# A change to a kernel

A Trainium2 kernel in raw Bass. Each change is traced through the code before it is run; then its result is given, and at the end why.

## The inputs

From the reference program:

~~~python
D_MODEL = 1024
BATCH = 1
SEQ = 1024
DEPTH = 1
DEC_BATCH = 1
DEC_SEQ = 64
PAST_LEN = 512
CHUNK = 64
Q_BLOCK = 128
H_FOX = 8
HD_FOX = 64
D_FOX = H_FOX * HD_FOX
D_CONV = 512
CONV_WIDTH = 31
CONV_STATE = CONV_WIDTH - 1
H_MEM = 4
HD_MEM = 128
D_MEM = H_MEM * HD_MEM
N_MEM = 256
N_BRANCH = 3
PEER_HEADS = 8
PEER_NKEYS = 128
PEER_N = PEER_NKEYS * PEER_NKEYS
PEER_DK = 256
PEER_TOPK = 16
PEER_TOK_BLOCK = 128
EPS = 1e-6
OFF_Q = 0
OFF_K = OFF_Q + D_FOX
OFF_V = OFF_K + D_FOX
OFF_F = OFF_V + D_FOX
OFF_GLU = OFF_F + H_FOX
OFF_MQ = OFF_GLU + 2 * D_CONV
OFF_G = OFF_MQ + D_MEM
IN_COLS = OFF_G + N_BRANCH * D_MODEL
kernel_name = 'fox_conformer_memory_peer_stream_step'
_drawn_inputs = setup_inputs
def setup_inputs(seed: int = 0) -> dict:
    key = jax.random.key(seed)
    ks = iter(jax.random.split(key, 40))
    def nrm(shape, scale):
        return jax.random.normal(next(ks), shape, jnp.float32) * scale
    def gain(shape):
        return 1.0 + nrm(shape, 0.05)
    L = DEPTH
    return {
        'x_prompt': nrm((BATCH, SEQ, D_MODEL), 1.0),
        'x_sample': nrm((DEC_BATCH, DEC_SEQ, D_MODEL), 1.0),
        'mem_prompt': nrm((BATCH, N_MEM, D_MODEL), 1.0),
        'cache_fox_k': nrm((L, DEC_BATCH, PAST_LEN, H_FOX, HD_FOX), 1.0),
        'cache_fox_v': nrm((L, DEC_BATCH, PAST_LEN, H_FOX, HD_FOX), 1.0),
        'cache_fox_logf': jax.nn.log_sigmoid(2.5 + nrm((L, DEC_BATCH, PAST_LEN, H_FOX), 0.5)),
        'cache_conv': nrm((L, DEC_BATCH, CONV_STATE, D_CONV), 0.5),
        'cache_mem_k': nrm((L, DEC_BATCH, N_MEM, H_MEM, HD_MEM), 1.0),
        'cache_mem_v': nrm((L, DEC_BATCH, N_MEM, H_MEM, HD_MEM), 1.0),
        'norm1_w': gain((L, D_MODEL)),
        'w_in': nrm((L, D_MODEL, IN_COLS), D_MODEL ** -0.5),
        'b_forget': 2.5 + nrm((L, H_FOX), 0.5),
        'fox_q_norm': gain((L, HD_FOX)),
        'fox_k_norm': gain((L, HD_FOX)),
        'w_fox_o': nrm((L, D_FOX, D_MODEL), D_FOX ** -0.5),
        'w_dw': nrm((L, CONV_WIDTH, D_CONV), CONV_WIDTH ** -0.5),
        'b_dw': nrm((L, D_CONV), 0.02),
        'conv_ln_w': gain((L, D_CONV)),
        'conv_ln_b': nrm((L, D_CONV), 0.02),
        'w_conv_o': nrm((L, D_CONV, D_MODEL), D_CONV ** -0.5),
        'mem_norm_w': gain((L, D_MODEL)),
        'w_mem_kv': nrm((L, D_MODEL, 2 * D_MEM), D_MODEL ** -0.5),
        'mem_q_norm': gain((L, HD_MEM)),
        'mem_k_norm': gain((L, HD_MEM)),
        'w_mem_o': nrm((L, D_MEM, D_MODEL), D_MEM ** -0.5),
        'w_out': nrm((L, D_MODEL, D_MODEL), D_MODEL ** -0.5),
        'norm2_w': gain((L, D_MODEL)),
        'peer_w_q': nrm((L, D_MODEL, PEER_HEADS * PEER_DK), D_MODEL ** -0.5),
        'peer_keys1': nrm((L, PEER_HEADS, PEER_NKEYS, PEER_DK // 2), (PEER_DK // 2) ** -0.5),
        'peer_keys2': nrm((L, PEER_HEADS, PEER_NKEYS, PEER_DK // 2), (PEER_DK // 2) ** -0.5),
        'peer_u': nrm((L, PEER_N, D_MODEL), D_MODEL ** -0.5),
        'peer_v': nrm((L, PEER_N, D_MODEL), 0.3),
    }
def setup_inputs(seed=0):
    import zlib
    import numpy as np
    out = dict(_drawn_inputs(seed))
    spreads = {}
    factors = {'cache_fox_logf': 21.532,
     'fox_q_norm': 4.113,
     'b_dw': 2.803,
     'conv_ln_b': 4.258,
     'mem_q_norm': 7.335}
    for name, (base, spread) in spreads.items():
        noise = np.random.default_rng([zlib.crc32(name.encode()), seed]).standard_normal(out[name].shape)
        drawn = base * np.exp(spread * noise) if base else spread * noise
        out[name] = __import__('jax').numpy.asarray(drawn.astype(out[name].dtype))
    for name, factor in factors.items():
        out[name] = (out[name] * factor).astype(out[name].dtype)
    return out
~~~

## The kernel

This version passes the check below. Parts that the changes do not touch are left out, as marked.

~~~python
from contextlib import ExitStack
import concourse.bass as bass
from concourse import mybir
F32 = mybir.dt.float32
F32R = mybir.dt.float32r
U32 = mybir.dt.uint32
ALU = mybir.AluOpType
ACT = mybir.ActivationFunctionType
AX = mybir.AxisListType.X
P = 128
D = 1024
KC = D // P
SEQ = 1024
NT = SEQ // P
SAM = 64
SAMPLE = NT
PAST = 512
TOK = SEQ + P
HF, DF = 8, 64
HM, DM = 4, 128
# ... lines 21 to 25 left out
NH, NK, TOPK = 8, 128, 16
# ... lines 27 to 29 left out
C_GLU = 3 * HF * DF + HF
# ... lines 31 to 33 left out
S0 = 1
BANK = 512
CONV_OUT = SEQ + HIST + SAM
class Chain:
    def __init__(self, eng, sem):
        self.eng, self.sem, self.n = eng, sem, 0
# ... lines 40 to 50 left out
class Phase:
# ... lines 52 to 63 left out
    def sem(self, name, start=S0):
        sem = self.nc.alloc_semaphore(name=f"{self.tag}_{name}")
        if start:
            self.started.append(sem)
        return sem
    def start(self):
        engines = (self.nc.sync, self.nc.gpsimd, self.nc.scalar, self.nc.tensor, self.nc.vector)
        for k, sem in enumerate(self.started):
# ... lines 72 to 85 left out
TILE_ROWS = [P] * NT + [SAM]
SPANS = ((0, BANK), (BANK, BANK), (SEQ, SAM))
IN_CHUNKS = ("g0", "mk", "g1", "mv", "ga", "gb", "g2", "g3", "g4", "v", "g5", "q", "k", "mq")
NORMS = {"mk": DM, "q": DF, "k": DF, "mq": DM}
# ... lines 90 to 93 left out
SCORE_ROWS = DF + DECAY_ROWS
DECAY_STORES = 24
class Group:
    def __init__(self, chunk, at, j=0):
        self.chunk, self.at, self.j = chunk, at, j
        self.kind = ("norm" if chunk in NORMS else "copy" if chunk in ("v", "mv") else chunk if chunk in ("ga", "gb", "f") else "gate")
        self.rows = P if chunk in ("mk", "mv") else TILE_ROWS[at] if self.kind in ("norm", "copy", "gate") else P
def front_groups():
# ... lines 102 to 111 left out
    for i, g in enumerate(groups):
        g.i = i
        before = groups[:i]
        g.norm = sum(o.kind == "norm" for o in before)
        g.by_act = sum(o.kind in ("copy", "gate") for o in before)
        g.kept = sum(o.kind in ("copy", "gate", "ga", "gb") for o in before)
        g.span = sum(o.kind == "gb" for o in before)
    return groups
def front(nc, io, scr, c, first_head):
    groups = front_groups()
    NB, XS, MEMS = 4, NT + 1 + NMEM // P, NMEM // P
    first = {name: next(g.i for g in groups if g.chunk == name) for name in IN_CHUNKS + ("f",)}
    last = {name: max(g.i for g in groups if g.chunk == name) for name in IN_CHUNKS + ("f",)}
    column = {"q": 0, "k": HF * DF, "v": 2 * HF * DF, "ga": C_GLU, "gb": C_GLU + DC, "mq": C_MQ}
    column.update({f"g{n}": C_G + n * BANK for n in range(GATES // BANK)})
    ROW_RING = 3
    with Phase(nc, "front") as p:
        xh, xl = (p.sb(f"x_T_{n}", [P, KC, SEQ + SAM], F32R) for n in ("upper", "lower"))
# ... lines 130 to 138 left out
        aT = p.sb("conv_input_T", [P, CT, 2 * HIST + SEQ + SAM])
# ... lines 140 to 144 left out
        sums = p.sb("head_sums", [P, 2, BANK // DF])
# ... lines 146 to 152 left out
        pC, pT = p.banks("products", NB), p.banks("turned", 4)
        cached = p.sb("cached_rows", [P, CACHED_RING, BANK])
        logits, run = y[0:HF, 0, 0:SEQ + SAM], y[0:HF, 1, 0:SEQ + SAM]
        key_row = rows[0:HF].rearrange("p a n -> p (a n)")[:, 0:SEQ + SAM]
# ... lines 157 to 159 left out
        past_T, suffix, ones = (kept[0:HF, k, :] for k in range(ROW_RING))
# ... lines 161 to 189 left out
        k_p, v_p = by_rows("fox_k_prompt"), by_rows("fox_v_prompt")
        k_s, v_s = sample_rows("fox_k_sample"), sample_rows("fox_v_sample")
        def rows_of(xi):
            return TILE_ROWS[xi] if xi <= NT else P
        def turned_x(xi, part):
            if xi <= NT:
                return (xh if part == "upper" else xl)[:, :, xi * P:xi * P + TILE_ROWS[xi]]
            return (mh if part == "upper" else ml)[:, :, (xi - NT - 1) * P:(xi - NT) * P]
# ... lines 198 to 203 left out
        def stored(r, m):
            return sum(g.chunk in ("k", "mk") and g.norm % ROW_RING == r for g in norm_groups[:m])
# ... lines 206 to 208 left out
        def parts_until(ti):
            return sum(o < ti for o in in_parts)
        def turned_stores(ti, b):
            return sum(64 if o in in_parts else 32 for o in range(b, ti, 2))
        p.start()
        with nc.Block() as block:
            @block.sync
            def _(sp):
# ... lines 217 to 242 left out
                sp.dma_start(fw[:], io["w_in"][0, :, 3 * HF * DF:C_GLU].rearrange("(k p) n -> p k n", p=P)).then_inc(s_fw, 16)
# ... lines 244 to 246 left out
                def store(g):
                    if g.kind in ("copy", "gate"):
# ... lines 249 to 252 left out
                        elif g.chunk == "v":
                            dst = v_s if g.at == SAMPLE else v_p[g.at]
# ... lines 255 to 262 left out
                def store_turned(ti, dst, n, low=None):
                    sp.wait_ge(s_turnk, S0 + ti + 1)
                    if low is not None:
                        for k in range(2):
                            sp.dma_start(dst[k::2].rearrange("h d t -> d h t"), stage[k * DF:(k + 1) * DF, ti % 2, :, 0:n]).then_inc(s_tout[ti % 2], 16)
                        sp.wait_ge(s_low, S0 + parts_until(ti + 1))
                        for k in range(2):
                            sp.dma_start(low[k::2].rearrange("h d t -> d h t"), lower_of(ti)[k * DF:(k + 1) * DF, :, 0:n]).then_inc(s_tout[ti % 2], 16)
# ... lines 271 to 273 left out
                def store_norm_turned(g):
# ... lines 275 to 279 left out
                    elif g.chunk == "q":
                        low, dst = (scr["qT"][:, k * DF:(k + 1) * DF, t0:t0 + g.rows] for k in range(2))
                    else:
                        at = SEQ + PAST if g.at == SAMPLE else t0
                        dst, low = (scr["kT"][:, k * DF:(k + 1) * DF, at:at + g.rows] for k in range(2))
                    store_turned(turn_index[g.i], dst, g.rows, low)
                def store_past():
                    sp.wait_ge(s_pkey, S0 + 1)
                    for k, src in ((2, suffix), (3, past_T)):
                        sp.dma_start(scr["kT"][:, 2 * DF + k, SEQ:SEQ + PAST], src).then_inc(s_decout, 16)
                    for k in range(2):
                        for at in range(0, SEQ + PAST + SAM, BANK):
                            n = min(BANK, SEQ + PAST + SAM - at)
                            sp.dma_start(scr["kT"][:, 2 * DF + k, at:at + n], ones[:, 0:n]).then_inc(s_decout, 16)
                        for at, n in SPANS:
                            sp.dma_start(scr["qT"][:, 2 * DF + 2 + k, at:at + n], minus[:, 0:n]).then_inc(s_decout, 16)
                def store_decay():
                    sp.wait_ge(s_krow, S0 + 1)
                    for k, src in ((0, key_row), (1, run)):
                        sp.dma_start(scr["kT"][:, 2 * DF + 2 + k, 0:SEQ], src[:, 0:SEQ]).then_inc(s_decout, 16)
                        sp.dma_start(scr["kT"][:, 2 * DF + 2 + k, SEQ + PAST:SEQ + PAST + SAM], src[:, SEQ:]).then_inc(s_decout, 16)
                        sp.dma_start(scr["qT"][:, 2 * DF + k, 0:SEQ + SAM], src).then_inc(s_decout, 16)
                    sp.wait_ge(s_lrows, S0 + 1)
                    sp.dma_start(io["fox_logf_prompt"][0, 0].rearrange("(t p) h -> p t h", p=P), logf[:, 0:NT, :]).then_inc(s_decout, 16)
                    sp.dma_start(io["fox_logf_sample"][0, 0], logf[0:SAM, NT, :]).then_inc(s_decout, 16)
# ... lines 305 to 312 left out
                for g in groups:
                    ci = IN_CHUNKS.index(g.chunk) if g.kind != "f" else 0
                    if g.i == first[g.chunk] and 0 < ci < len(IN_CHUNKS) - 1:
                        load_w(ci + 1)
                    if g.i == first["gb"]:
# ... lines 318 to 329 left out
                    i = g.i - first["ga"] - 1
                    if 0 <= i < PAST // P:
                        store_turned(MEMS + i, scr["kT"][:, 0:DF, SEQ + i * P:SEQ + (i + 1) * P], P,
                                     scr["kT"][:, DF:2 * DF, SEQ + i * P:SEQ + (i + 1) * P])
# ... lines 334 to 350 left out
                for b in range(ROW_RING):
                    sp.wait_ge(s_nout[b], S0 + 16 * stored(b, len(norm_groups)))
                    sp.wait_ge(s_kout[b], S0 + 16 * sum(g.kind in ("copy", "gate") and g.by_act % ROW_RING == b for g in groups))
# ... lines 354 to 380 left out
            def _(pe):
# ... lines 382 to 384 left out
                def turn_x(xi):
# ... lines 386 to 389 left out
                    for k in range(KC):
                        ins = pe.transpose(pT[:, 2 * (xi % 2) + k // 4, k % 4 * P:k % 4 * P + n], x[xi % 2][0:n, k * P:(k + 1) * P], c.ident[0:n, 0:n])
# ... lines 392 to 402 left out
                def group(g):
# ... lines 404 to 410 left out
                    for k in range(KC):
                        if g.i == first[g.chunk] and g.kind != "f":
                            pe.wait_ge(s_wl, S0 + KC * ci + k + 1)
                        for m, (xpart, part) in enumerate((("upper", "upper"), ("upper", "lower"), ("lower", "upper"))):
                            xs = xh if xpart == "upper" else xl
                            if g.kind in ("ga", "gb", "f"):
                                t0, n = SPANS[g.at]
                                w = (fh if part == "upper" else fl)[:, k, :] if g.kind == "f" else \
                                    (wh if part == "upper" else wl)[b][:, k, g.j * P:(g.j + 1) * P]
                                out = pC[0:HF if g.kind == "f" else P, bank, 0:n]
                                ins = pe.matmul(out, w, xs[:, k, t0:t0 + n], start=(k == 0 and m == 0), stop=(k == KC - 1 and m == 2))
                            else:
                                xi = NT + 1 + g.at if g.chunk in ("mk", "mv") else g.at
                                xs = turned_x(xi, xpart)
                                ins = pe.matmul(pC[0:g.rows, bank, :], xs[:, k, :], (wh if part == "upper" else wl)[b][:, k, :],
                                                start=(k == 0 and m == 0), stop=(k == KC - 1 and m == 2))
                    ins.then_inc(s_group, 1)
                def turn_norm(g):
# ... lines 429 to 433 left out
                    for h in range(CT):
                        ins = pe.transpose(pT[:, turned_of(ti), h * P:h * P + g.rows], rows[0:g.rows, g.norm % ROW_RING, h * P:(h + 1) * P],
                                           c.ident[0:g.rows, 0:g.rows])
                    ins.then_inc(s_turn, 1)
                def turn_cached(i):
# ... lines 439 to 442 left out
                    for h in range(CT):
                        ins = pe.transpose(pT[:, turned_of(ti), h * P:(h + 1) * P], src[:, h * P:(h + 1) * P], c.ident[:])
# ... lines 445 to 452 left out
                for g in groups:
# ... lines 454 to 462 left out
                    if 0 <= g.i - first["ga"] < CACHED:
                        turn_cached(g.i - first["ga"])
                    if g.i == first["ga"]:
                        pe.wait_ge(s_past, S0 + 16)
                        for i in range(PAST // P):
                            ins = pe.transpose(pT[0:HF, 1, i * P:(i + 1) * P], past[:, i, :], c.ident[:])
                        ins.then_inc(s_pturn, 1)
                    if g.i == last["gb"]:
                        pe.wait_ge(s_logf, S0 + 1)
                        for t in range(NT + 1):
                            n = TILE_ROWS[t]
                            ins = pe.transpose(pT[0:n, 3, t * HF:(t + 1) * HF], logits[:, t * P:t * P + n], c.ident[0:HF, 0:HF])
                        ins.then_inc(s_lturn, 1)
                    if g.i == first["g2"] + 1:
# ... lines 477 to 479 left out
                        for e, at in enumerate((HIST + SEQ - HIST, 2 * HIST + SEQ + SAM - HIST)):
                            for j in range(CT):
                                ins = pe.transpose(pT[0:HIST, 1 + 2 * e, j * P:(j + 1) * P], aT[:, j, at:at + HIST], c.ident[:])
# ... lines 483 to 486 left out
            def _(act):
# ... lines 488 to 494 left out
                def upper(xi):
# ... lines 496 to 502 left out
                    for k in range(KC):
                        ins = act.activation(turned_x(xi, "upper")[:, k, :], pT[:, 2 * (xi % 2) + k // 4, k % 4 * P:k % 4 * P + n], ACT.Copy,
# ... lines 505 to 508 left out
                def take(g):
# ... lines 510 to 519 left out
                    elif g.kind in ("copy", "gate"):
                        r = g.by_act
                        if g.i == first["g2"]:
# ... lines 523 to 543 left out
                def keep_turned(ti, n):
# ... lines 545 to 548 left out
                    act.activation(dst.bitcast(F32R) if ti in in_parts else dst, pT[:, turned_of(ti), :].rearrange("p (h t) -> p h t", t=P)[:, :, 0:n], ACT.Copy)\
# ... lines 550 to 556 left out
                for g in groups:
# ... lines 558 to 560 left out
                    if 0 <= g.i - first["ga"] - 1 < CACHED:
                        keep_turned(MEMS + g.i - first["ga"] - 1, P)
# ... lines 563 to 568 left out
            def _(dve):
# ... lines 570 to 578 left out
                def lower(xi):
# ... lines 580 to 582 left out
                    for k in range(KC):
                        ins = dve.scalar_tensor_tensor(turned_x(xi, "lower")[:, k, :], pT[:, 2 * (xi % 2) + k // 4, k % 4 * P:k % 4 * P + n],
# ... lines 585 to 588 left out
                def take(g):
                    if g.kind == "norm":
# ... lines 591 to 595 left out
                        dve.tensor_reduce(sums[0:g.rows, m % 2, 0:H], heads(squares[0:g.rows, :]), AX, ALU.add).then_inc(s_ss, 1)
# ... lines 597 to 610 left out
                    elif g.kind == "f":
                        t0, n = SPANS[g.at]
                        dve.wait_ge(s_group, S0 + g.i + 1)
                        dve.tensor_scalar(logits[:, t0:t0 + n], pC[0:HF, g.i % NB, 0:n], bias[:, 0:1], None, ALU.add).then_inc(s_fgt, 1)
# ... lines 615 to 620 left out
                def lower_turned(ti, n):
# ... lines 622 to 624 left out
                    dve.tensor_tensor(lower_of(ti)[:, :, 0:n], pT[:, turned_of(ti), :].rearrange("p (h t) -> p h t", t=P)[:, :, 0:n],
                                      stage[:, ti % 2, :, 0:n], ALU.subtract).then_inc(s_low, 1)
                def past_keys():
                    dve.wait_ge(s_pturn, S0 + 1)
                    for r in range(ROW_RING):
                        dve.wait_ge(s_kout[r], S0 + 16 * sum(g.kind in ("copy", "gate") and g.by_act % ROW_RING == r for g in groups[:first["ga"]]))
                    s.step(dve.memset(zeros, 0.0))
                    s.step(dve.memset(ones, 1.0))
                    s.step(dve.memset(minus, -1.0))
                    s.link(dve.tensor_copy(past_T, pT[0:HF, 1, :][:, ::-1]))
                    s.link(dve.tensor_tensor_scan(suffix, past_T, zeros[:, 0:PAST], 0.0, ALU.add, ALU.add))
# ... lines 636 to 639 left out
                def decay():
# ... lines 641 to 649 left out
                    s.step(dve.tensor_tensor_scan(run[:, 0:SEQ], logits[:, 0:SEQ], zeros, 0.0, ALU.add, ALU.add))
                    s.link(dve.tensor_tensor_scan(run[:, SEQ:], logits[:, SEQ:], zeros[:, 0:SAM], 0.0, ALU.add, ALU.add))
# ... lines 652 to 654 left out
                def logf_rows():
                    dve.wait_ge(s_lturn, S0 + 1)
                    s.step(dve.tensor_copy(logf[:, 0:NT, :], pT[:, 3, 0:NT * HF].rearrange("p (t h) -> p t h", h=HF)))
                    s.wait()
                    dve.tensor_copy(logf[0:SAM, NT, :], pT[0:SAM, 3, NT * HF:(NT + 1) * HF]).then_inc(s_lrows, 1)
                def conv_ends():
                    dve.wait_ge(s_eturn, S0 + 1)
                    s.step(dve.tensor_copy(ends[:, 0, :], pT[0:HIST, 1, :]))
                    s.wait()
                    dve.tensor_copy(ends[:, 1, :], pT[0:HIST, 3, :]).then_inc(s_ends, 1)
                def conv():
# ... lines 666 to 668 left out
                    for j in range(CT):
# ... lines 670 to 672 left out
                        t.link(dve.tensor_scalar(yj, a[:, 0:CONV_OUT], taps[:, j, 0:1], c.vec[:, V_BDW + j:V_BDW + j + 1], ALU.mult, ALU.add))
                        for k in range(1, CW):
                            ins = dve.scalar_tensor_tensor(yj, a[:, k:k + CONV_OUT], taps[:, j, k:k + 1], yj, ALU.mult, ALU.add)
# ... lines 676 to 694 left out
                for g in groups[first["mk"]:first["g1"]]:
# ... lines 696 to 703 left out
                for g in groups[first["ga"]:first["gb"]]:
                    take(g)
                decay()
                for g in groups[first["gb"]:last["gb"] + 1]:
# ... lines 708 to 711 left out
                for g in groups[first["q"]:]:
# ... lines 713 to 717 left out
def load_head(sp, scr, head, h, sem):
    qT, kT, q2, k2 = head
    sp.dma_start(qT[:], scr["qT"][h, 0:2 * DF, 0:SEQ + SAM]).then_inc(sem, 16)
    for k in range(2):
        sp.dma_start(kT[k * DF:(k + 1) * DF, :], scr["kT"][h, 0:DF, 0:SEQ + PAST + SAM]).then_inc(sem, 16)
    sp.dma_start(q2[0:SCORE_ROWS, :], scr["qT"][h, DF:DF + SCORE_ROWS, 0:SEQ + SAM]).then_inc(sem, 16)
    sp.dma_start(k2[0:SCORE_ROWS, :], scr["kT"][h, DF:DF + SCORE_ROWS, 0:SEQ + PAST + SAM]).then_inc(sem, 16)
# ... lines 725 to 729 left out
class Unit:
    def __init__(self, n):
        self.n, self.head, self.tile = n, n // (NT + 1), n % (NT + 1)
        self.fox = n < FOX_UNITS
        self.h = self.head if self.fox else self.head - HF
# ... lines 735 to 738 left out
        if self.fox:
            self.k_at, self.keys = (SEQ, PAST + SAM) if sample else (0, (self.tile + 1) * P)
            self.blocks = [(NT + j, P) for j in range(PAST // P)] + [(NT + PAST // P, SAM)] if sample else [(j, P) for j in range(self.tile + 1)]
        else:
            self.k_at, self.keys = NMEM * sample, NMEM
            self.blocks = [(NMEM // P * sample + j, P) for j in range(NMEM // P)]
        self.part = 2 if sample else self.tile // 4
        self.span = 3 * self.head + self.part
        self.col = 0 if sample else self.tile % 4 * P
        self.groups = [self.blocks[i:i + 4] for i in range(0, len(self.blocks), 4)]
        self.first, self.last = self.tile in (0, 4, SAMPLE), self.tile in (3, 7, SAMPLE)
        self.by_pool = not self.fox or self.tile % 2 == 1
class Span:
    def __init__(self, units):
        u = units[-1]
        self.n, self.fox, self.h, self.b, self.head, self.part = u.span, u.fox, u.h, u.b, u.head, u.part
        self.at, self.cols = units[0].q_at, sum(v.rows for v in units)
        self.blocks = [(vt, keys, units[j - 4 * self.part].col if self.fox and self.part < 2 and j > 4 * self.part else 0)
                       for j, (vt, keys) in enumerate(u.blocks)]
        self.groups = sum(len(v.groups) for v in units)
def attention_plan():
    units = [Unit(n) for n in range(UNITS)]
    step = -FOX_AHEAD
    for u in units:
        step = max(step, u.n - (FOX_AHEAD if u.fox else MEM_AHEAD))
        u.step, u.col_at = step, u.n % COLUMNS
        if u.fox:
            at = 2 * (u.head + (u.tile % 4) // 2 if u.tile < 4 else u.head + u.tile) % 4
            u.banks = [at + u.tile % 2] if u.tile < 4 else [at, at + 1]
        else:
            u.banks = [u.n % 4]
        u.slot, u.at = (u.n % PROBS, 0) if u.fox else (u.n // 2 % PROBS, u.n % 2 * BANK)
        before = units[:u.n]
        u.banks_after = max([o.n + 1 for o in before if set(o.banks) & set(u.banks)], default=0)
        u.probs_after = max([o.n + 1 for o in before if o.slot == u.slot and (o.fox or u.fox or o.at == u.at)], default=0)
    count = 0
    for u in units:
        u.group = [count + k for k in range(len(u.groups))]
        count += len(u.groups)
    spans = [Span([u for u in units if u.span == s]) for s in range(3 * (HF + HM))]
    for s in spans:
        s.until = max(u.group[-1] for u in units if u.span == s.n) + 1
    return units, spans
def blocks_at(n, spans):
    head, tile = n // (NT + 1), n % (NT + 1)
    now = []
    if 4 <= tile < SAMPLE and 0 <= head < HF + HM:
        s = spans[3 * head]
        now.append((s, [b for b in range(len(s.blocks)) if b * 4 // len(s.blocks) == tile - 4]))
    for h, place in ((head, tile - SAMPLE), (head - 1, tile + 1)):
        if 0 <= h < HF + HM and 0 <= place < 4:
            s = spans[3 * h + 1]
            now.append((s, [b for b in range(len(s.blocks)) if b * 4 // len(s.blocks) == place]))
    if tile == 3 and head:
        s = spans[3 * head - 1]
        now.append((s, list(range(len(s.blocks)))))
    return now
class AttentionBuffers:
    def __init__(self, lent, tag="attn", first_head=None):
        def sb(name, shape, dt=F32):
            return lent.sb(f"{tag}_{name}", shape, dt)
        pairs = [(sb(f"q_T{b}", [P, SEQ + SAM]), sb(f"k_T{b}", [P, SEQ + PAST + SAM])) for b in range(2)]
        self.pT = [sb(f"probs_T{k}", shape) for k, shape in enumerate(([P, NT // 2, BANK], [P, NT, BANK], [P, PAST // P + 1, SAM]))]
        self.v = [sb(f"v{b}", [P, NT + PAST // P + 1, P]) for b in range(2)]
        self.probs = [sb(f"probs{k}", [P, 2 * BANK]) for k in range(PROBS)]
        self.heads = [pairs[b] + (sb(f"q_second{b}", [P, SEQ + SAM]), sb(f"k_second{b}", [P, SEQ + PAST + SAM])) for b in range(2)]
        if first_head:
            self.heads[0] = first_head
        self.top, self.total, self.inv = (sb(n, [P, COLUMNS]) for n in ("row_max", "row_sum", "row_scale"))
def attention(nc, io, scr, c, late):
    units, spans = attention_plan()
    n_past = PAST // P
    END = UNITS + 4
# ... lines 812 to 821 stand in the diff
        s_by_pool, s_sums, s_o = p.sem("scaled_by_pool"), p.sem("summed"), p.sem("out_kept")
        def by_pool(n):
            return sum(u.by_pool for u in units[:n])
        def scaled_wait(eng, n):
            if units[n - 1].by_pool:
                eng.wait_ge(s_by_pool, S0 + by_pool(n))
            else:
                eng.wait_ge(s_scaled, S0 + n - by_pool(n))
        def kept(count, engine):
            return (count + 1 - engine) // 2
        p.start()
        with nc.Block() as block:
            @block.sync
            def _(sp):
                v_p = io["fox_v_prompt"][0, 0].rearrange("(t p) h d -> h p t d", p=P)
                v_c = io["cache_fox_v"][0, 0].rearrange("(t p) h d -> h p t d", p=P)
                v_s = io["fox_v_sample"][0, 0].rearrange("t h d -> h t d")
                m_p = io["mem_v_prompt"][0, 0].rearrange("(t p) h d -> h p t d", p=P)
                m_c = io["cache_mem_v"][0, 0].rearrange("(t p) h d -> h p t d", p=P)
                def load(head):
                    b = head % 2
                    if head >= 2:
                        sp.wait_ge(s_scores, S0 + (NT + 1) * (head - 1))
                    if head == 0:
                        sp.sem_inc(s_in[b], 16 * HEAD_LOADS)
                    elif head < HF:
                        load_head(sp, scr, bufs.heads[b], head, s_in[b])
                    else:
                        h = head - HF
                        sp.dma_start(qT[b][:], scr["mqT"][h, :, 0:SEQ + SAM]).then_inc(s_in[b], 16)
                        sp.dma_start(kT[b][:, 0:NMEM], scr["mkT"][0, h]).then_inc(s_in[b], 16)
                        sp.dma_start(kT[b][:, NMEM:2 * NMEM], scr["mkT"][1, h]).then_inc(s_in[b], 16)
# ... lines 854 to 864 stand in the diff
                for head in range(HF + HM):
                    load(head)
                    if 2 <= head < 5:
                        late.w_branch[("fox", "mem", "conv")[head - 2]].load(sp)
                    if head == 5:
                        for name, dst in (("peer_keys1", late.h2), ("peer_keys2", late.x2[0])):
                            sp.dma_start(dst[:].rearrange("p (h d) -> p h d", h=NH), io[name][0].rearrange("h k d -> k h d")).then_inc(late.s_keys, 16)
                    if head == HF + 1:
                        for t in range(2):
                            sp.dma_start(late.y[t][:], scr["y"].rearrange("j p t -> p j t")[:, :, t * P:(t + 1) * P]).then_inc(late.s_yin[t], 16)
                        for r in range(2):
                            sp.dma_start(late.gates[r][:], scr["gates"][0, :, GATE_AT[r] * D:(GATE_AT[r] + 1) * D]).then_inc(late.s_gin[r], 16)
            def rows_of(u):
                return probs[u.slot][0:u.rows, u.at:u.at + u.keys]
            def scores_of(u):
# ... lines 880 to 887 stand in the diff
                        pool.wait_ge(s_inv, S0 + u.n + 1)
                        pool.tensor_scalar(rows_of(u), rows_of(u), inv[0:u.rows, k:k + 1], None, ALU.mult).then_inc(s_by_pool, 1)
            @block.tensor
            def _(pe):
                def scores(u):
                    loads = lambda head: 16 * sum(HEAD_LOADS if o < HF else 3 for o in range(head % 2, head + 1, 2))
                    q_cols = slice(u.q_at, u.q_at + u.rows)
                    if u.tile == 0:
                        pe.wait_ge(s_in[u.b], S0 + loads(u.head))
                    pe.wait_ge(s_exp, S0 + u.banks_after)
                    for at in range(0, u.keys, BANK):
                        n = min(BANK, u.keys - at)
                        bank = u.banks[at // BANK]
                        k_cols = slice(u.k_at + at, u.k_at + at + n)
                        if u.fox:
                            pe.matmul(S[0:u.rows, bank, 0:n], qT[u.b][:, q_cols].bitcast(F32R), kT[u.b][:, k_cols].bitcast(F32R), start=True, stop=False)
                            ins = pe.matmul(S[0:u.rows, bank, 0:n], q2[u.b][0:SCORE_ROWS, q_cols].bitcast(F32R),
                                            k2[u.b][0:SCORE_ROWS, k_cols].bitcast(F32R), start=False, stop=True)
                        else:
                            ins = pe.matmul(S[0:u.rows, bank, 0:n], qT[u.b][:, q_cols], kT[u.b][:, k_cols], start=True, stop=True)
                    ins.then_inc(s_scores, 1)
                def turn(u):
                    scaled_wait(pe, u.n + 1)
                    for g, blocks in zip(u.group, u.groups):
                        pe.wait_ge(s_kept[g % 2], S0 + g // 2)
                        for k, (vt, keys) in enumerate(blocks):
                            at = (vt - u.blocks[0][0]) * P
                            ins = pe.transpose(T[0:keys, g % 2, k * P:k * P + u.rows], probs[u.slot][0:u.rows, u.at + at:u.at + at + keys],
                                               c.ident[0:u.rows, 0:u.rows])
                        ins.then_inc(s_turn, 1)
                def sums(s, some):
                    if 0 in some:
                        for e in range(2):
                            pe.wait_ge(s_kept[e], S0 + kept(s.until, e))
                        pe.wait_ge(s_o, S0 + max(0, s.n - 1))
                        if s.part == 0:
# ... lines 924 to 931 stand in the diff
                    if 0 <= n < UNITS:
                        turn(units[n])
                    for u in units:
                        if u.step == n:
                            scores(u)
                    for s, some in blocks_at(n, spans):
                        sums(s, some)
            def keep(eng, copy, u, e):
                for k, (g, blocks) in enumerate(zip(u.group, u.groups)):
                    if g % 2 == e:
                        keys = blocks[0][1]
                        eng.wait_ge(s_turn, S0 + g + 1)
                        eng.wait_ge(s_sums, S0 + max(0, u.span - 2))
                        copy(pT[u.part][0:keys, 4 * k:4 * k + len(blocks), u.col:u.col + u.rows],
                             T[0:keys, e, :].rearrange("p (k t) -> p k t", t=P)[:, 0:len(blocks), 0:u.rows]).then_inc(s_kept[e], 1)
            @block.scalar
            def _(act):
                def exps(u):
                    k = u.col_at
                    act.wait_ge(s_max, S0 + u.n + 1)
                    if u.probs_after:
                        act.wait_ge(s_turn, S0 + units[u.probs_after - 1].group[-1] + 1)
                    act.wait_ge(s_inv, S0 + max(0, u.n - COLUMNS + 1))
                    act.activation(rows_of(u), scores_of(u), ACT.Exp, bias=top[0:u.rows, k:k + 1],
                                   accum_out=total[0:u.rows, k:k + 1]).then_inc(s_exp, 1)
                def scaled(u):
                    k = u.col_at
                    act.wait_ge(s_inv, S0 + u.n + 1)
                    act.activation(rows_of(u), rows_of(u), ACT.Copy, scale=inv[0:u.rows, k:k + 1]).then_inc(s_scaled, 1)
                for n in range(-FOX_AHEAD, UNITS):
                    for u in units:
                        if u.step + 1 == n and not u.by_pool:
                            scaled(u)
                    if n >= 0:
                        keep(act, lambda dst, src: act.activation(dst, src, ACT.Copy), units[n], 0)
                    for u in units:
                        if u.step == n:
                            exps(u)
            @block.vector
            def _(dve):
                def maxes(u):
                    k = u.col_at
                    dve.wait_ge(s_scores, S0 + u.n + 1)
                    dve.wait_ge(s_exp, S0 + max(0, u.n - COLUMNS + 1))
                    if u.fox:
                        own = scores_of(u)[:, u.keys - u.rows:u.keys]
                        dve.tensor_tensor(own, own, c.causal[0:u.rows, 0:u.rows], ALU.add).then_inc(s_masked, 1)
                        dve.wait_ge(s_masked, S0 + u.n + 1)
                    dve.tensor_reduce(top[0:u.rows, k:k + 1], scores_of(u), AX, ALU.max, negate=True).then_inc(s_max, 1)
                def row_scale(u):
                    k = u.col_at
                    dve.wait_ge(s_exp, S0 + u.n + 1)
# ... lines 984 to 994 stand in the diff
                    for u in units:
                        if u.step + 1 == n:
                            row_scale(u)
                    if 0 <= n < UNITS:
                        keep(dve, lambda dst, src: dve.tensor_copy(dst, src), units[n], 1)
                    for u in units:
                        if u.step == n:
                            maxes(u)
                    for s, some in blocks_at(n, spans):
                        if len(s.blocks) - 1 in some:
                            out(s)
U_RING, V_RING = 8, 8
GROUP = 4
COLS = 32
DIAGS = 8
HEADS_AHEAD = 4
V_LAG, V_LAG_LAST = 12, 5
STEPS = NH * TOPK * NT + NH * TOPK // 2
HEADS = NH * (NT + 1)
GATE_AT = (0, 2, 1)
ROUTE, SCORES_READ = 23, 6
SHARE, SHARE_AT, SHARE_LAG = 8, 3, 13
def tile_of(n):
    return min(n // (NH * TOPK), SAMPLE)
def head_of(n):
    if n < NH * TOPK * NT:
        return n // TOPK, n % TOPK
    n -= NH * TOPK * NT
    return NH * NT + n // (TOPK // 2), n % (TOPK // 2)
def head_end(H):
    return TOPK * (H + 1) if H < NH * NT else NH * TOPK * NT + TOPK // 2 * (H - NH * NT + 1)
def tile_end(t):
    return head_end(NH * (t + 1) - 1)
def by_vector(m):
    return m < NH * TOPK * NT and m % SHARE == SHARE_AT
def vector_sums(m):
    return (min(m, NH * TOPK * NT) + SHARE - 1 - SHARE_AT) // SHARE
def tensor_sums(m):
    return m - vector_sums(m)
class Weights:
    def __init__(self, phase, name, source):
        self.source, self.pieces = source, source.shape[0] // P
        self.buf = phase.sb(name, [P, self.pieces, source.shape[1]])
        self.ready = phase.sem(f"{name}_in_sbuf")
    def load(self, sp):
        for k in range(self.pieces):
            sp.dma_start(self.buf[:, k, :], self.source[k * P:(k + 1) * P, :]).then_inc(self.ready, 16)
    def wait(self, eng):
        eng.wait_ge(self.ready, S0 + 16 * self.pieces)
class Late:
    def __init__(self, nc, io, p, first_head):
        self.p = p
        sb = p.sb
        self.h2, self.h2T, self.x2 = sb("h2", [P, D]), sb("h2_T", [P, KC, P]), [sb("x2_0", [P, D])]
        self.keysT = sb("keys_T", [P, 2 * NH, NK])
        self.stats, self.mv, self.std, self.rstd = sb("ln_stats", [P, 6]), sb("ln_mean_var", [P, 2]), sb("ln_std", [P, 1]), sb("ln_scale", [P, 1])
        self.ss, self.root, self.inv = sb("x2_sum", [P, 1]), sb("x2_root", [P, 1]), sb("x2_scale", [P, 1])
        self.idx, self.g = sb("expert_idx", [P, HEADS_AHEAD, TOPK], U32), sb("expert_gate", [P, HEADS_AHEAD, TOPK])
        self.twins = sb("twin_identity", [P, SAM])
# ... lines 1054 to 1062 left out
        with Lent(nc, None) as lent:
            self.foxT, self.memT = lent.sb("fox_T", [P, DC // P, SEQ + SAM]), lent.sb("mem_T", [P, HM, SEQ + SAM])
            lent.sem = p.sem
            self.w_branch = {n: Weights(lent, f"w_{n}_o", io[f"w_{n}_o"][0]) for n in ("fox", "mem", "conv")}
# ... lines 1067 to 1075 left out
        half = NH // 2 * 2 * NK
        self.w_out = Weights(p, "w_out", io["w_out"][0])
        self.w_q = [Weights(p, "w_q_low", io["peer_w_q"][0][:, 0:half])]
# ... lines 1079 to 1085 left out
        self.w_q.append(Weights(p, "w_q_high", io["peer_w_q"][0][:, half:2 * half]))
def merge_and_experts(nc, io, scr, c, L, p):
    h2, h2T, x2, mT, gain, keysT = L.h2, L.h2T, L.x2, L.mT, L.gain, L.keysT
# ... lines 1089 to 1105 left out
    s_u, s_v = p.sems("u_gathered", U_RING, start=0), p.sems("v_gathered", V_RING, start=0)
# ... lines 1107 to 1119 left out
    with nc.Block() as block:
        @block.sync
        def _(sp):
# ... lines 1123 to 1132 left out
            def load_x(t):
                if t < SAMPLE:
                    sp.dma_start(x2[t % 2][:], x_p[t]).then_inc(s_x[t % 2], 16)
                else:
                    for k in range(2):
                        sp.dma_start(x2[t % 2][k * SAM:(k + 1) * SAM, :], io["x_sample"][0]).then_inc(s_x[t % 2], 16)
# ... lines 1139 to 1173 left out
            sp.dma_start(io["y_sample"][0], x2[SAMPLE % 2][0:SAM, :]).then_inc(s_yout, 16)
            sp.wait_ge(s_yout, S0 + 16 * (NT + 1))
        @block.gpsimd
        def _(pool):
# ... lines 1178 to 1184 left out
            for n in range(STEPS + V_LAG_LAST):
# ... lines 1186 to 1197 left out
                while m <= n - lag:
# ... lines 1199 to 1202 left out
                    pool.indirect_dma_start(v[m % V_RING][:], None, io["peer_v"][0],
                                            bass.IndirectOffsetOnAxis(ap=rows_of(m), axis=0)).then_inc(s_v[m % V_RING], 16)
                    m += 1
        @block.tensor
        def _(pe):
# ... lines 1208 to 1229 left out
            def product(t, br):
                n = TILE_ROWS[t]
                name = ("fox", "mem", "conv")[br]
                lhs = convT[:, :, 0:n] if br == 2 else (L.memT if br else L.foxT)[:, :, t * P:t * P + n]
# ... lines 1234 to 1266 left out
            def query(R):
# ... lines 1268 to 1273 left out
                for k in range(KC):
                    ins = pe.matmul(pQ[:, 0, 0:2 * NK], h2T[:, k, :], wq.buf[:, k, R % 4 * 2 * NK:(R % 4 + 1) * 2 * NK],
# ... lines 1276 to 1331 left out
            for n in range(STEPS):
# ... lines 1333 to 1376 left out
                rows, k = SAM if t == SAMPLE else P, tensor_sums(n)
                pe.wait_ge(s_diag, S0 + k + 1)
                pe.wait_ge(s_v[n % V_RING], 16 * (n // V_RING + 1))
                for h in range(2):
                    ins = pe.matmul(acc[0:rows, h, :], diag[k % DIAGS][:, 0:rows], v[n % V_RING][:, h * BANK:(h + 1) * BANK],
                                    start=(at == 0), stop=(n == tile_end(t) - 1), skip_group_check=True)
                ins.then_inc(s_sum, 1)
        @block.scalar
        def _(act):
# ... lines 1386 to 1412 left out
            def keep_h2(t):
                act.wait_ge(s_hturn, S0 + t + 1)
                act.wait_ge(s_q, S0 + NH * t)
                act.activation(h2T[:], pH[:].rearrange("p a (k t) -> p (a k) t", t=P), ACT.Copy).then_inc(s_hT, 1)
# ... lines 1417 to 1428 left out
            def diagonals(G):
                act.wait_ge(s_wt, S0 + G + 1)
                for n in range(GROUP * G, GROUP * (G + 1)):
# ... lines 1432 to 1436 left out
                    rows = SAM if tile_of(n) == SAMPLE else P
                    act.activation(diag[k % DIAGS][:, 0:rows], twins[:] if rows == SAM else c.ident[:], ACT.Copy,
                                   scale=wt[:, n % COLS:n % COLS + 1]).then_inc(s_diag, 1)
            def gelu(G):
                cols = slice(GROUP * G % COLS, GROUP * G % COLS + GROUP)
                act.wait_ge(s_dot, S0 + GROUP * (G + 1))
                act.activation(gl[:, cols], dots[:, cols], ACT.Gelu).then_inc(s_gelu, 1)
# ... lines 1444 to 1514 left out
        def _(dve):
            dve.wait_ge(s_iota, S0 + 1)
            dve.tensor_tensor(twins[:], c.ident[:, 0:SAM], c.ident[:, SAM:P], ALU.add).then_inc(s_twins, 1)
# ... lines 1518 to 1520 left out
            def route(R, piece):
# ... lines 1522 to 1539 left out
                elif piece == 5:
                    s.wait()
                    s.step(dve.tensor_copy(topf[:], topi[:]))
                    s.step(dve.tensor_tensor(pairs(cand), top[:, 0, :].unsqueeze(2).broadcast_to([P, TOPK, TOPK]),
                                             top[:, 1, :].unsqueeze(1).broadcast_to([P, TOPK, TOPK]), ALU.add))
# ... lines 1545 to 1575 left out
                elif piece == 14:
                    s.wait()
                    s.step(dve.tensor_reduce(pick[:], pairs(hot[:]), AX, ALU.add))
                elif piece == 15:
# ... lines 1580 to 1582 left out
                    dve.scalar_tensor_tensor(idx[:, a, :], pick[:, 0:TOPK], float(NK), pick[:, TOPK:], ALU.mult, ALU.add).then_inc(s_done, 1)
                    assert s.taken == ROUTE * (R + 1), s.taken
                    if R >= NH * NT:
                        dve.wait_ge(s_done, S0 + R + 1)
                        halves(twin_idx[:, a, :], idx[:, a, :], s_tidx)
            def halves(dst, src, done):
                half = TOPK // 2
                dve.tensor_copy(dst[0:SAM], src[0:SAM, 0:half]).then_inc(done, 1)
                dve.tensor_copy(dst[SAM:P], src[SAM:P, half:]).then_inc(done, 1)
            def gate(R):
# ... lines 1593 to 1597 left out
                if R >= NH * NT:
                    dve.wait_ge(s_gate, S0 + R + 1)
                    halves(twin_g[:, a, :], g[:, a, :], s_tg)
            def residual(t):
                dve.wait_ge(s_x[t % 2], S0 + 16 * (t // 2 + 1 + (t == SAMPLE)))
                dve.wait_ge(s_outp, S0 + t + 1)
                dve.tensor_tensor(x2[t % 2][:], pH[:].rearrange("p a n -> p (a n)"), x2[t % 2][:], ALU.add).then_inc(s_x2, 1)
# ... lines 1605 to 1620 left out
            def total(t):
                rows = SAM if t == SAMPLE else P
# ... lines 1623 to 1628 left out
                dve.tensor_tensor(x2[t % 2][0:rows, :], rows_sum, x2[t % 2][0:rows, :], ALU.add).then_inc(s_y, 1)
            def dot(n):
                dve.wait_ge(s_u[n % U_RING], 16 * (n // U_RING + 1))
                dve.tensor_tensor_reduce(u[n % U_RING][:], u[n % U_RING][:], h2_rows, 1.0, 0.0, ALU.mult, ALU.add,
                                         dots[:, n % COLS:n % COLS + 1]).then_inc(s_dot, 1)
            def vector_sum(m):
# ... lines 1635 to 1637 left out
                dve.wait_ge(s_v[m % V_RING], 16 * (m // V_RING + 1))
                dve.wait_ge(s_vsum, S0 + vector_sums(m))
                dve.scalar_tensor_tensor(x2[t % 2][:], v[m % V_RING][:], wt[:, k:k + 1], x2[t % 2][:], ALU.mult, ALU.add).then_inc(s_vsum, 1)
            def weights(G):
                H, j = head_of(GROUP * G)
                cols = slice(GROUP * G % COLS, GROUP * G % COLS + GROUP)
# ... lines 1644 to 1650 left out
                dve.tensor_tensor(wt[:, cols], gl[:, cols], gates, ALU.mult).then_inc(s_wt, 1)
# ... lines 1652 to 1664 left out
            def gated(t, br):
# ... lines 1666 to 1672 left out
                for h in range(2):
                    cols = slice(h * BANK, (h + 1) * BANK)
                    gate_of, dst = gates[r % 2][0:n, cols], m[t % 2][0:n, cols]
# ... lines 1676 to 1678 left out
                    if br:
                        sums.link(dve.tensor_tensor(dst, dst, gate_of, ALU.add))
# ... lines 1681 to 1728 left out
OUTS = (("y_prompt", (1, SEQ, D)), ("y_sample", (1, SAM, D)),
        ("fox_k_prompt", (1, 1, SEQ, HF, DF)), ("fox_v_prompt", (1, 1, SEQ, HF, DF)), ("fox_logf_prompt", (1, 1, SEQ, HF)),
        ("conv_prompt", (1, 1, HIST, DC)),
        ("mem_k_prompt", (1, 1, NMEM, HM, DM)), ("mem_v_prompt", (1, 1, NMEM, HM, DM)),
        ("fox_k_sample", (1, 1, SAM, HF, DF)), ("fox_v_sample", (1, 1, SAM, HF, DF)), ("fox_logf_sample", (1, 1, SAM, HF)),
# ... lines 1734 to 1736 left out
def build(nc, io):
    scr = {name: nc.dram_tensor(f"scr_{name}", shape, F32).ap() for name, shape in (
        ("qT", (HF, 2 * DF + DECAY_ROWS, TOK)), ("kT", (HF, 2 * DF + DECAY_ROWS, PAST + TOK)),
        ("mqT", (HM, DM, TOK)), ("mkT", (2, HM, DM, NMEM)), ("gates", (NT + 1, P, GATES)),
        ("y", (CT, P, CONV_OUT)), ("m", (NT + 1, P, D)))}
    with ExitStack() as stack:
# ... lines 1743 to 1747 left out
        with Lent(nc, "right") as lent:
            first_head = AttentionBuffers(lent, "first").heads[0]
        front(nc, io, scr, c, first_head)
        with Phase(nc, "late") as p:
            late = Late(nc, io, p, first_head)
            attention(nc, io, scr, c, late)
            merge_and_experts(nc, io, scr, c, late, p)
# ... lines 1755 to 1758 left out
def kernel(**inputs):
# ... lines 1760 to 1765 left out
    for name in INS:
        a = _np.ascontiguousarray(inputs[name])
        arrays[f"in_{name}"] = a
        io[name] = nc.dram_tensor(f"in_{name}", a.shape, _mybir.dt.from_np(a.dtype), kind="ExternalInput").ap()
    for name, shape in OUTS:
        io[name] = nc.dram_tensor(f"out_{name}", shape, F32, kind="ExternalOutput").ap()
# ... lines 1772 to 1774 left out
~~~

## The check

Each version is built for the chip and then run in the instruction-level simulator with its race detector on. The run must end, and the outputs must be finite and agree with the reference within bounds. A version can fail by a data race, a semaphore race, a deadlock, NaN or inf, wrong values, a read of memory that it has not written, or a refusal by the build. The simulator fills memory that was never written with NaN and refuses most reads of bytes that still belong to an earlier tile.

## Change 1, to the kernel above

~~~diff
--- before.py
+++ after.py
@@ -812,10 +812,10 @@
     with Phase(nc, "attn") as p:
         bufs, foxT, memT = late.attention, late.foxT, late.memT
         qT, kT, q2, k2 = zip(*bufs.heads)
-        v, probs, pT = bufs.v, bufs.probs, bufs.pT
+        v, probs, pT, half = bufs.v, bufs.probs, bufs.pT, late.h2T[:].rearrange("p k t -> p (k t)")
         top, total, inv = bufs.top, bufs.total, bufs.inv
         S, T, O = p.banks("scores", 4), p.banks("turned", 2), p.banks("out", 2)
-        s_ones, s_masked = p.sem("ones"), p.sem("masked")
+        s_masked, s_half = p.sem("masked"), p.sem("half_sums")
         s_in, s_v = p.sems("queries_and_keys_in_sbuf", 2), p.sems("values_in_sbuf", 2)
         s_scores, s_max, s_exp, s_inv, s_scaled = (p.sem(n) for n in ("scored", "max", "exp", "row_scale", "scaled"))
         s_turn, s_kept = p.sem("probs_turned"), p.sems("probs_T_kept", 2)
@@ -854,11 +854,9 @@
                     if head >= 2:
                         sp.wait_ge(s_sums, S0 + 3 * (head - 1))
                     if head < HF:
-                        sp.wait_ge(s_ones, S0 + 2)
-                        cols = slice(b * DF, (b + 1) * DF)
-                        sp.dma_start(v[b][:, 0:NT, cols], v_p[head]).then_inc(s_v[b], 16)
-                        sp.dma_start(v[b][:, NT:NT + n_past, cols], v_c[head]).then_inc(s_v[b], 16)
-                        sp.dma_start(v[b][0:SAM, NT + n_past, cols], v_s[head]).then_inc(s_v[b], 16)
+                        sp.dma_start(v[b][:, 0:NT, 0:DF], v_p[head]).then_inc(s_v[b], 16)
+                        sp.dma_start(v[b][:, NT:NT + n_past, 0:DF], v_c[head]).then_inc(s_v[b], 16)
+                        sp.dma_start(v[b][0:SAM, NT + n_past, 0:DF], v_s[head]).then_inc(s_v[b], 16)
                     else:
                         sp.dma_start(v[b][:, 0:NMEM // P, :], m_p[h]).then_inc(s_v[b], 16)
                         sp.dma_start(v[b][:, NMEM // P:2 * NMEM // P, :], m_c[h]).then_inc(s_v[b], 16)
@@ -880,8 +878,6 @@
                 return S[0:u.rows, u.banks[0]:u.banks[-1] + 1, :].rearrange("p a n -> p (a n)")[:, 0:u.keys]
             @block.gpsimd
             def _(pool):
-                pool.memset(v[0][:, :, DF:], 1.0).then_inc(s_ones, 1)
-                pool.memset(v[1][:, :, 0:DF], 1.0).then_inc(s_ones, 1)
                 for u in units:
                     if u.by_pool:
                         k = u.col_at
@@ -924,8 +920,12 @@
                             pe.wait_ge(s_v[s.b], S0 + 16 * sum(3 if o < HF else 2 for o in range(s.b, s.head + 1, 2)))
                     for i in some:
                         vt, keys, at = s.blocks[i]
-                        ins = pe.matmul(O[:, s.n % 2, at:s.cols], v[s.b][0:keys, vt, :], pT[s.part][0:keys, i, at:s.cols],
-                                        start=(i == 0), stop=(i == len(s.blocks) - 1), skip_group_check=True)
+                        if s.fox:
+                            ins = pe.matmul(O[i % 2 * DF:(i % 2 + 1) * DF, s.n % 2, at:s.cols], v[s.b][0:keys, vt, 0:DF], pT[s.part][0:keys, i, at:s.cols],
+                                            start=(i < 2), stop=(i >= len(s.blocks) - 2), skip_group_check=True)
+                        else:
+                            ins = pe.matmul(O[:, s.n % 2, at:s.cols], v[s.b][0:keys, vt, :], pT[s.part][0:keys, i, at:s.cols],
+                                            start=(i == 0), stop=(i == len(s.blocks) - 1), skip_group_check=True)
                         if i == len(s.blocks) - 1:
                             ins.then_inc(s_sums, 1)
                 for n in range(-FOX_AHEAD, END):
@@ -984,11 +984,19 @@
                     if u.n >= COLUMNS:
                         scaled_wait(dve, u.n - COLUMNS + 1)
                     dve.reciprocal(inv[0:u.rows, k:k + 1], total[0:u.rows, k:k + 1]).then_inc(s_inv, 1)
+                def halves(n):
+                    return sum(2 if o.blocks[1][2] else 1 for o in spans[:n] if o.fox)
                 def out(s):
                     dve.wait_ge(s_sums, S0 + s.n + 1)
                     if s.fox:
-                        mine = slice(s.b * DF, (s.b + 1) * DF)
-                        dve.tensor_copy(foxT[mine, s.h // 2, s.at:s.at + s.cols], O[mine, s.n % 2, 0:s.cols]).then_inc(s_o, 1)
+                        mine, odd = slice(s.b * DF, (s.b + 1) * DF), slice(DF, 2 * DF)
+                        first = s.blocks[1][2]
+                        if first:
+                            dve.tensor_copy(foxT[mine, s.h // 2, s.at:s.at + first], O[0:DF, s.n % 2, 0:first]).then_inc(s_half, 1)
+                        dve.tensor_copy(half[odd, 0:s.cols - first], O[0:DF, s.n % 2, first:s.cols]).then_inc(s_half, 1)
+                        dve.wait_ge(s_half, S0 + halves(s.n + 1))
+                        dve.tensor_tensor(foxT[mine, s.h // 2, s.at + first:s.at + s.cols], O[odd, s.n % 2, first:s.cols], half[odd, 0:s.cols - first],
+                                          ALU.add).then_inc(s_o, 1)
                     else:
                         dve.tensor_copy(memT[:, s.h, s.at:s.at + s.cols], O[:, s.n % 2, 0:s.cols]).then_inc(s_o, 1)
                 for n in range(-FOX_AHEAD, END):
~~~

### Trace

**Step 1, the hunks.**
- Hunk 1: `half` becomes a flat view [P, 1024] of `late.h2T`. `s_ones` goes and `s_half` arrives.
- Hunk 2: the value loads lose `wait_ge(s_ones, S0 + 2)`. They always land in columns 0:DF of `v[b]`, no longer in `b*DF`.
- Hunk 3: the two Pool memsets of ones are gone.
- Hunk 4: fox sums use 64 columns of `v`. Block i goes to partitions `i % 2 * DF` of `O[:, s.n % 2]`, with start on i < 2 and stop on the last two blocks.
- Hunk 5: `out` joins the two halves through `half`, counted by `s_half`.

**Step 2, the removed wait and memsets.** The Pool increments of `s_ones` and its only printed wait leave together, so no wait is orphaned. Did the ones matter to any value? Earlier, `out` read only the `mine` rows of `O`, so the ones fed discarded rows. Who writes what is read now? The fox matmul reads `v[s.b][0:keys, vt, 0:DF]`. Slots 0..7 come from `v_p`, 8..11 from `v_c`, and slot 12 on 64 partitions from `v_s`. The sample's last block has keys = 64, so only the loaded rows of slot 12 are read. Memory heads read all 128 columns of slots 0..3, and `m_p` and `m_c` load all 128. Nothing unwritten is read.

The first two loads now start without waiting for Pool. The memsets had written the same buffers with no wait in front of them, and sp already fills `kT` of head 1 at that point. For head 2 onward `wait_ge(s_sums, S0 + 3*(head-1))` covers reuse: head 2 waits for three spans, all of head 0. PE still waits on `s_v` for 3 × 16 per fox head, and three loads remain.

**Step 3, the sum loop, part 0.** Span 0 has `blocks` (0,128,0), (1,128,128), (2,128,256), (3,128,384), cols = 512. `blocks_at` gives one block at each of tiles 4, 5, 6 and 7.
- i=0: O[0:64, 0, 0:512], start.
- i=1: O[64:128, 0, 128:512], start.
- i=2: O[0:64, 0, 256:512], accumulates, stop.
- i=3: O[64:128, 0, 384:512], accumulates, stop, increments `s_sums`.

Does the start at i=1 clear the bits of i=0 in the same bank? The Trainium skill's PSUM page makes the zero region the bank times the 32-partition quadrants written. The first uses quadrants 0 and 1, the second 2 and 3, so groups in different quadrants are independent. i=2 lands on columns that i=0 wrote, and i=3 on columns that i=1 wrote. Columns 0:128 of the upper half are never written in this span.

**Step 4, parts 1 and 2.** Part 1 has eight blocks, two per place: tile 8, then tiles 0, 1, 2 of the next head. Offsets are 0 for j ≤ 4, then 128, 256, 384 for j = 5, 6, 7. Block 1 starts at column 0, so the upper half covers 0:512 at once. Stop falls on 6 and 7.

Part 2 has five blocks, cols = 64, all at 0. Even blocks 0, 2, 4 and odd 1, 3; stop on 3 and 4; block 4 uses K = 64. Each half's last block has stop.

Does one increment on the last matmul cover the other half? The TensorE page has matmuls complete in program order, so the increment on block len-1 comes after both halves. Operands: K = 128 with M = 64 at output partitions 0 or 64 gives legal column tiles, and N ≤ 512 is one bank. All row tiles start at 0, so no two row tiles share a bank; different column tiles may.

**Step 5, `out` over real numbers.** Span 0 (b=0): first = 128. The copy of O[0:64, 0, 0:128] fills foxT[0:64, 0, 0:128]. The copy of O[0:64, 0, 128:512] fills half[64:128, 0:384]. The add takes O[64:128, 0, 128:512] and half[64:128, 0:384] into foxT[0:64, 0, 128:512]. The unwritten upper columns 0:128 are not read.

Span 1: first = 0, one copy of 512 columns into half, which has 1024. Span 2: 64 columns. For head 1, `mine` is 64:128 and the copies move partitions 0..63 to 64..127, both legal starting quadrants. The add has one PSUM input and one SBUF input, so the two-PSUM limit and the two-SBUF-quadrant hang do not apply.

**Step 6, the `s_half` count.** `halves(1)` = 2, `halves(2)` = 3, `halves(3)` = 4, then 6 after span 3. Issued increments: 2, 1, 1, 2. Spans finish in order: 3h at tile 7, 3h+1 at tile 2 of the next head, 3h+2 at tile 3. Each wait asks for every increment issued so far, so no other increments can meet it early. The VectorE page says same-engine read-after-write needs a semaphore; the wait before the add supplies it. The last fox span asks S0 + 32, and 8 heads × 4 = 32 are made.

**Step 7, reuse of `half` and `O`.** Can the copy of span n+1 overwrite `half` while the add of span n reads? PE for span n+1 waits `s_o` only for spans before n, so no semaphore orders this write-after-read. Both are VectorE instructions. The PSUM page calls the VectorE queue strict FIFO, and the VectorE page has the next op start after the pipe empties, so the read precedes the write; the stated hazard is read-after-write. For `O`, `s_o` fires on the add, and the add waited for both copies, so PE's `wait_ge(s_o, S0 + max(0, s.n - 1))` still covers every read of the bank. Both foxT pieces are likewise finished at `s_o`.

**Step 8, is `h2T` free?** `late.h2T` is its own tile in `Late`, taken through `p.sb`. In attention the key loads target `late.h2` and `late.x2[0]`, not `h2T`. Its printed writer, `keep_h2`, waits for `s_hturn` in `merge_and_experts`, after attention. Its first read there is after `keep_h2` has written it. Some lines of `Late` and of the merge are left out; no printed line conflicts.

**Step 9, weighing.** Values, bits, counts and partitions agree on every kind of span. The riskiest access is `half[odd, ...]`: its read is closed by `dve.wait_ge(s_half, S0 + halves(s.n + 1))`, and its rewrite rests on VectorE's queue order. What remains of doubt is a race report on that rewrite. The forecast is a pass.

Verdict before the run: it passes the check (chance of passing: 85 in 100).

### Result

The version failed with a data race.

~~~text
RaceCondition: Single-core race (core 0)
WRITE(late_h2_T) without proper synchronization with prior op READ(late_h2_T) which is DVE instruction #755, but this WRITE is only synchronized with DVE instructions through #754.
Prior Instruction I-9420 : DVE TensorTensor wait:S[attn_half_sums]>=32 out=[dt.float32@fox_T_set+282304:[[4352, 64], [1, 512]]] in=[dt.float32@attn_out_ps_set+65536:[[1024, 64], [1, 512]], dt.float32@late_h2_T_set+65536:[[1024, 64], [1, 512]]] op=AluOpType.add  update:S[attn_out_kept]++1
Current Instruction I-9431 : DVE TensorCopy wait:S[attn_summed]>=25 out=[dt.float32@late_h2_T_set+65536:[[1024, 64], [1, 64]]] in=[dt.float32@attn_out_ps_set+512:[[1024, 64], [1, 64]]]  update:S[attn_half_sums]++1
~~~

## Trying a fix

The message names the write-after-read that step 7 excused by VectorE queue order. Prior I-9420 waits for `attn_half_sums` >= 32, which is S0 + `halves(23)` = 1 + 31, so it is span 22's add, reading `half[odd, 0:512]`. Current I-9431 waits for `attn_summed` >= 25, S0 + 23 + 1, so it is span 23's copy into columns 0:64 of the same rows. The copy waits only for `s_sums`; PE's sums for span 23 had waited for `s_o` only through span 21. Thus nothing orders DVE #755 before the copy, although both run on VectorE. The new shared `half` in `out` sets this off. A repair needs a wait for every earlier add before the copy; `s_o` already counts them, so no new semaphore or buffer is needed.

~~~diff
--- before.py
+++ after.py
@@ -994,4 +994,5 @@
                         if first:
                             dve.tensor_copy(foxT[mine, s.h // 2, s.at:s.at + first], O[0:DF, s.n % 2, 0:first]).then_inc(s_half, 1)
+                        dve.wait_ge(s_o, S0 + s.n)
                         dve.tensor_copy(half[odd, 0:s.cols - first], O[0:DF, s.n % 2, first:s.cols]).then_inc(s_half, 1)
                         dve.wait_ge(s_half, S0 + halves(s.n + 1))
~~~

Spans leave `out` in order and each raises `s_o` once, so S0 + `s.n` is reached exactly when the previous span's add has completed. That add was issued earlier on the same engine and depends on nothing later, so the wait cannot deadlock, and span 0 passes at S0. The race on `half` closes for every fox span, including those not reported. A hidden conflict over `late.h2T` in left-out lines remains possible but seems unlikely. Chance of passing: 92 in 100.

The patched version passed the check.

The pass confirms that the added wait closes the reported race on `half`, and no second fault shows; the patched version was not run on a chip. The patch cures the missing order and keeps both halves of the sum. It gives up any overlap of the copy into `half` with the previous span's add. The first copy, into `foxT`, stays outside the new wait. The doubt about left-out uses of `late.h2T` was a guess, and no race with such a use was reported.

## Why change 1 failed

The rule is the message's own: on one VectorE queue, program order alone does not count as synchronization. For the earlier spans the cover was accidental. While fox units are still being scored, `maxes` runs before `out` and waits on `s_masked` for a later VectorE instruction than the previous add. Span 22 comes four trips after span 21, when no fox unit is left to score; there the order goes through ScalarE: a later `maxes` raises `s_max`, `exps` waits for it, and `row_scale` waits for `s_exp` on the next trip. Span 23 comes one trip after span 22, which is too soon for that round trip. Whether a chip would be harmed is unsettled: the VectorE page measures stale read-after-write and lets a next op that is not held start earlier.

The trace in hindsight. Step 7 asked about the right pair, noted that "no semaphore orders this write-after-read", then closed it: "the next op start after the pipe empties, so the read precedes the write". That took only part of the VectorE page, which calls the drain a start-to-start gap and adds that a next op not held starts earlier. It also let hardware order stand in for the semaphore order that the race detector asks for. Step 9 named the doubt and still ranked it too low.

No step asked which VectorE self-waits fall between two `out` calls. The `if u.fox:` around `s_masked` in `maxes` shows that this self-wait ends with the fox units while spans 22 and 23 are still to come. The patched version no longer leans on it. The span, bank and semaphore counts in steps 3 to 6 hold on a recount.

To carry over. When a change adds a single scratch buffer that one VectorE loop rewrites each trip, find the semaphore wait that puts the previous trip's last read before the new write, and check it on the last trips, where waits made for other work may have ended.
